# A change to a kernel

A Trainium2 kernel in Tile. Each change is traced through the code before it is run; then its result is given, and at the end why.

## The inputs

From the reference program:

~~~python
D_MODEL = 1024
BATCH = 1
SEQ = 1024
DEPTH = 1
D_CONV = D_MODEL
CONV_A_WIDTH = 3
EXPAND = 2
D_INNER = EXPAND * D_MODEL
HEAD_DIM = 64
N_HEADS = D_INNER // HEAD_DIM
N_GROUPS = 4
D_STATE = 128
SSD_CONV_WIDTH = 4
CHUNK = 128
D_XBC = D_INNER + 2 * N_GROUPS * D_STATE
D_FF = 2816
FFN_CONV_WIDTH = 3
N_IN = 2 * D_MODEL + 3 * D_CONV + D_INNER + D_XBC + N_HEADS
EPS = 1e-5
DT_MIN = 1e-3
DT_MAX = 1e-1
kernel_name = "hybrid_shortconv_ssd_gated_merge_convffn"
_drawn_inputs = setup_inputs
def setup_inputs(seed: int = 0) -> dict:
    key = jax.random.key(seed)
    ks = jax.random.split(key, 24)
    f32 = jnp.float32
    def nrm(k, shape, scale):
        return jax.random.normal(k, shape, f32) * scale
    dt0 = jnp.exp(jax.random.uniform(ks[9], (DEPTH, N_HEADS), f32)
                  * (np.log(DT_MAX) - np.log(DT_MIN)) + np.log(DT_MIN))
    dt_bias = dt0 + jnp.log(-jnp.expm1(-dt0))
    return {
        "x": nrm(ks[0], (BATCH, SEQ, D_MODEL), 1.0),
        "norm_mix_w": 1.0 + nrm(ks[1], (DEPTH, D_MODEL), 0.02),
        "w_in": nrm(ks[2], (DEPTH, D_MODEL, N_IN), D_MODEL ** -0.5),
        "conv_a_w": nrm(ks[3], (DEPTH, CONV_A_WIDTH, D_CONV), CONV_A_WIDTH ** -0.5),
        "w_a_out": nrm(ks[4], (DEPTH, D_CONV, D_MODEL), D_CONV ** -0.5),
        "ssd_conv_w": nrm(ks[5], (DEPTH, SSD_CONV_WIDTH, D_XBC), SSD_CONV_WIDTH ** -0.5),
        "ssd_conv_b": nrm(ks[6], (DEPTH, D_XBC), 0.02),
        "dt_bias": dt_bias,
        "a_log": jnp.log(jax.random.uniform(ks[7], (DEPTH, N_HEADS), f32, 1.0, 16.0)),
        "d_skip": 1.0 + nrm(ks[8], (DEPTH, N_HEADS), 0.02),
        "ssd_norm_w": 1.0 + nrm(ks[10], (DEPTH, D_INNER), 0.02),
        "w_s_out": nrm(ks[11], (DEPTH, D_INNER, D_MODEL), D_INNER ** -0.5),
        "w_o": nrm(ks[12], (DEPTH, D_MODEL, D_MODEL), D_MODEL ** -0.5),
        "norm_ffn_w": 1.0 + nrm(ks[13], (DEPTH, D_MODEL), 0.02),
        "w_up": nrm(ks[14], (DEPTH, D_MODEL, 2 * D_FF), D_MODEL ** -0.5),
        "ffn_conv_w": nrm(ks[15], (DEPTH, FFN_CONV_WIDTH, D_FF), FFN_CONV_WIDTH ** -0.5),
        "ffn_conv_b": nrm(ks[16], (DEPTH, D_FF), 0.02),
        "w_down": nrm(ks[17], (DEPTH, D_FF, D_MODEL), D_FF ** -0.5),
        "final_norm_w": 1.0 + nrm(ks[18], (D_MODEL,), 0.02),
    }
def setup_inputs(seed=0):
    import zlib
    import numpy as np
    out = dict(_drawn_inputs(seed))
    spreads = {}
    factors = {'ssd_conv_b': 4.161,
     'd_skip': 8.0,
     'ssd_norm_w': 5.981,
     'norm_ffn_w': 4.302,
     'ffn_conv_b': 6.617,
     'final_norm_w': 2.902}
    for name, (base, spread) in spreads.items():
        noise = np.random.default_rng([zlib.crc32(name.encode()), seed]).standard_normal(out[name].shape)
        drawn = base * np.exp(spread * noise) if base else spread * noise
        out[name] = __import__('jax').numpy.asarray(drawn.astype(out[name].dtype))
    for name, factor in factors.items():
        out[name] = (out[name] * factor).astype(out[name].dtype)
    return out
~~~

## The kernel

This version passes the check below. Parts that the changes do not touch are left out, as marked.

~~~python
from contextlib import ExitStack
import concourse.bass as bass
import concourse.tile as tile
from concourse import mybir
from concourse._compat import with_exitstack
from concourse.masks import make_identity
F32 = mybir.dt.float32
F32R = mybir.dt.float32r
AF = mybir.ActivationFunctionType
ALU = mybir.AluOpType
PSUM = bass.MemoryType.PSUM
DRAM = bass.MemoryType.DRAM
P = 128
SEQ = 1024
DM = 1024
HALF = 512
NK = DM // P
NG = 4
NH = 32
HG = NH // NG
HD = 64
DFF = 2816
NFF = DFF // P
KF = NFF // 2
NCH = SEQ // P
EPS = 1e-5
GA, GS, BA, CA, VA, ZZ, XB, BB, CB = 0, 8, 16, 24, 32, 40, 56, 72, 76
NIN = 80 * P
NRAW, NW, NBIG, NB4, NC2, NT2, NROW = 4, 13, 14, 3, 6, 1, 6
LO_DVE = ("t1", "b22")
BEFORE = (
    ("xb", 16), ("z", 0), ("xb", 20), ("xb", 0), ("z", 2), ("xb", 2),
)
BESIDE = (
# ... lines 35 to 40 left out
STAGES = LOAD_M, LOAD_IN, DECAY, TRANS, LOAD_Z, DIAG, SQUARES, NORM, ROW = -9, -9, -6, -4, -3, 0, 3, 8, 10
AHEAD = 300
LATE, LATE4, FIN4 = 2, 4, 2
def f32(ap):
    return ap.bitcast(F32)
# ... lines 46 to 70 left out
):
    nc = tc.nc
    pe, dve, act, pool, sp = nc.tensor, nc.vector, nc.scalar, nc.gpsimd, nc.sync
    def mkpool(name, bufs, **kw):
        return ctx.enter_context(tc.tile_pool(name=name, bufs=bufs, **kw))
    cst = mkpool("cst", 1)
    wp = mkpool("wp", 1)
    big = mkpool("big", 1)
    scr = mkpool("scr", 1)
    dram = mkpool("dram", 1, space=DRAM)
    psm = mkpool("psm", 4, space=PSUM)
    mixer = ctx.enter_context(ExitStack())
    scm = mixer.enter_context(tc.tile_pool(name="scm", bufs=1))
    cur = {"b4": scm, "n": NB4}
    def big_tile(name, dt=F32, shape=(P, 4, HALF)):
        return big.tile(list(shape), dt, tag="big", name=name, bufs=NBIG)
    def s4(name):
        return scr.tile([P, SEQ + 4], F32, tag="s4", name=name, bufs=3)
    def b4(name, shape=(P, SEQ)):
        return cur["b4"].tile(list(shape), F32, tag="b4", name=name, bufs=cur["n"])
    def extra_tile(name, dt=F32, shape=(P, 4, HALF)):
        return cur["x"].tile(list(shape), dt, tag="x", name=name, bufs=4)
    def c2(name, dt=F32):
        return scr.tile([P, HALF], dt, tag="c2", name=name, bufs=NC2)
    def t2(name):
        return scr.tile([P, HALF], F32, tag="t2", name=name, bufs=NT2)
    def w2(name, dt=F32R):
        return wp.tile([P, HALF], dt, tag="w", name=name, bufs=NW)
    def row(name, w=2 * P):
        return cur["row"].tile([P, w], F32, tag="row", name=name, bufs=NROW)
    def tiny(name, w=1):
        return scr.tile([P, w], F32, tag="tiny", name=name, bufs=12)
    def mm_tile(name):
        return psm.tile([P, HALF], F32, tag="mm", name=name)
    def sd_tile(name):
        return psm.tile([P, HALF], F32, tag="sd", name=name)
    def const(shape, name, src=None):
        t = cst.tile(shape, F32, name=name)
        if src is not None:
            sp.dma_start(t, src)
        return t
    def split(v, hi, lo, eng=None):
        act.copy(hi, v)
        return (eng or pool).tensor_tensor(lo, v, f32(hi), op=ALU.subtract).ins
    def wsplit(v, name, eng=None):
        hi, lo = w2(f"h_{name}"), w2(f"l_{name}")
        mark["w"] = split(v, hi, lo, eng)
        return hi, lo
    def load(src, name, pool=None):
        raw = (pool or wp).tile([P, 1024], F32, tag="raw", name=f"raw_{name}", bufs=2 if pool else NRAW)
        sp.dma_start(raw, src)
        return raw
    halves = [slice(0, HALF), slice(HALF, SEQ)]
    ident = const([P, P], "ident")
    make_identity(nc, ident)
    nhalf = const([P, 1], "nhalf")
    dve.memset(nhalf, -0.5)
    epsc = const([P, 1], "epsc")
    dve.memset(epsc, EPS)
    pows = []
    def rms_rows(src, wb, name, dst, junk=None):
        ss = tiny(f"ss_{name}")
        act.activation(dst if junk is None else junk, src, AF.Square, accum_out=ss)
        rs = tiny(f"rs_{name}")
        dve.tensor_scalar(rs, ss, 1.0 / DM, EPS, op0=ALU.mult, op1=ALU.add)
        r = tiny(f"r_{name}")
        pows.append(pool.tensor_tensor(r, rs, nhalf, op=ALU.pow))
        mark["row"] = dve.scalar_tensor_tensor(dst, src, r, wb, op0=ALU.mult, op1=ALU.mult).ins
    def transposed(v, name, f=sd_tile):
        pts = []
        for q in range(2):
            pt = (sd_tile, f)[q](f"pt{q}_{name}")
            for k in range(4):
                kk = 4 * q + k
                pe.transpose(pt[:, k * P : (k + 1) * P], v[:, kk * P : (kk + 1) * P], ident)
            pts.append(pt.rearrange("p (k t) -> p k t", k=4))
        return pts
    mark = {}
    COMBOS = ("a11", "a12", "a22", "s1", "s2", "s3", "s4")
    def operand(name, first=True):
        names = COMBOS[:2] if first else COMBOS[2:]
        return {
            c: (big_tile(f"{name}{c}h", F32R), big_tile(f"{name}{c}l", F32R)) for c in names
        }
    def blocks(a):
        return a.rearrange("p (k t) -> p k t", k=4)
    def fill_first(A, v, t, name, keep=()):
        ts = slice(t * P, (t + 1) * P)
        for n, (pt, c) in enumerate(zip(transposed(v, name), ("a11", "a12"))):
            hi, lo = (a[:, :, ts] for a in A[c])
            act.copy(hi, pt)
            if n < len(keep) and n:
                act.copy(keep[n], pt)
                pool.tensor_tensor(lo, keep[n], f32(hi), op=ALU.subtract)
            else:
                dve.tensor_tensor(lo, pt, f32(hi), op=ALU.subtract)
                if n < len(keep):
                    (dve.tensor_copy if len(keep) == 2 else act.copy)(keep[n], pt)
    def fill_second(A, v, t, name, a11, a12=None, own=None):
        pts = transposed(v, f"{name}{t}", mm_tile)
        ts = slice(t * P, (t + 1) * P)
        def put(c, val, eng=dve):
            mark[c] = split(val, A[c][0][:, :, ts], A[c][1][:, :, ts], eng)
        s1, s3 = (blocks(v[:, h]) for h in halves)
        act.copy(s1, pts[1])
        dve.tensor_tensor(s1, s1, pts[0], op=ALU.add)
        put("s1", s1)
        put("a22", pts[1])
        dve.tensor_tensor(s3, a11, pts[0], op=ALU.subtract)
        s2 = a11
        dve.tensor_tensor(s2, pts[1], s3, op=ALU.subtract)
        yield
        put("s2", s2)
        if own is None:
            put("s3", s3, pool)
            yield
            s4 = blocks(c2(f"a12{name}{t}"))
            hi, lo = (f32(a[:, :, ts]) for a in A["a12"])
            pool.tensor_tensor(s4, hi, lo, op=ALU.add)
            dve.tensor_tensor(s4, s4, s2, op=ALU.subtract)
        else:
            s4 = blocks(own.tile([P, HALF], F32, tag="own", name=f"own{name}{t}", bufs=4))
            dve.tensor_tensor(s4, a12, s2, op=ALU.subtract)
            yield
            put("s3", s3, (pool, dve)[t % 2])
            yield
        put("s4", s4)
        yield
    def stage(gens):
        for g in gens:
            next(g)
    def product(ps, c, w, start=True, stop=True, held=False):
        hi, lo = (t.rearrange("p (k c) -> p k c", k=4) for t in w)
        n = 0
        for wt, ct in ((hi, c[0]), (hi, c[1]), (lo, c[0])):
            for k in range(4):
                mark["pe"] = pe.matmul(
                    ps, wt[:, k, :], ct[:, k, :],
                    start=(start and n == 0), stop=(stop and n == 11), skip_group_check=held,
                ).ins
                n += 1
    class Pair:
        def __init__(self, A, src1, src2, name, d1=None, d2=None, done=None, pool=None, r1=None):
            self.A, self.src2, self.name = A, src2, name
            self.d1, self.d2, self.done = d1, d2, done
            if r1 is None:
                r1 = load(src1, f"1{name}", pool)
            else:
                sp.dma_start(r1, src1)
            self.r1 = r1
            self.started, self.begun, self.v, self.on_dve = False, False, None, LO_DVE
        def prod(self, c, v, nm, ps=None):
            name = self.name
            new = ps is None
            if new:
                ps = (sd_tile if nm == "b21" else mm_tile)(f"p{nm}{name}")
            eng = dve if nm in self.on_dve else pool
            product(ps, self.A[c], wsplit(v, f"{nm}{name}", eng), new, held=True)
            tick()
            return ps
        def first(self, late=False, hold=True, place=None):
            self.started = True
            p = self.prod("a11", self.r1[:, :HALF], "b11")
            d1 = None if self.d1 is None else self.d1[:, :HALF]
            if place is None:
                place = (d1 if hold else c2(f"m1{self.name}"), d1)
            self.m1, self.c11 = place
            mark["act"] = act.copy(self.m1, p).ins
            self.hold, self.u = hold, p if hold else None
            p = self.prod("a12", self.r1[:, HALF:], "b21")
            dve.tensor_tensor(self.c11, self.m1, p, op=ALU.add)
            if not late:
                self.operands()
        def operands(self, place=t2, t4_first=False):
            name = self.name
            r1, r2 = self.r1, load(self.src2, f"2{name}")
            (b11, b21), (b12, b22) = ([r[:, h] for h in halves] for r in (r1, r2))
            self.t1, self.t2, self.t3, self.t4, self.b22 = b11, place(f"t2{name}"), b12, b21, b22
            sums = [
                (self.t1, b12, b11), (self.t2, b22, self.t1), (self.t3, b22, b12), (b21, b21, self.t2),
            ]
            if t4_first:
                sums[2:] = sums[:1:-1]
            with ExitStack() as held:
                for n, (o, a, b) in enumerate(sums):
                    i = pool.tensor_tensor(o, a, b, op=ALU.subtract)
                    if t4_first and n == 2:
                        held.enter_context(tc.issue_after(i.ins))
        def so_far(self, o, c, w, nm):
            if self.hold:
                mark["act"] = act.copy(o, self.prod(c, w, nm, self.u)).ins
            else:
                i = dve.tensor_tensor(o, self.m1, self.prod(c, w, nm), op=ALU.add)
                mark["dve"], self.m1 = i.ins, o
        def s2(self):
            self.u2 = c2(f"u2{self.name}")
            self.so_far(self.u2, "s2", self.t2, "t2")
        def s1(self):
            self.v = self.prod("s1", self.t1, "t1")
        def s3(self):
            u3 = c2(f"u3{self.name}")
            self.so_far(u3, "s3", self.t3, "t3")
            dve.tensor_tensor(self.d2[:, HALF:], u3, self.v, op=ALU.add)
            if self.begun:
                c21 = self.d1[:, HALF:]
                dve.tensor_tensor(c21, c21, u3, op=ALU.add)
        def early(self):
            self.s1()
            mark["act"] = act.copy(self.d1[:, HALF:], self.prod("a22", self.t4, "t4")).ins
            self.begun = True
        def a22(self):
            if not self.begun:
                self.so_far(self.d1[:, HALF:], "a22", self.t4, "t4")
        def s4(self):
            self.prod("s4", self.b22, "b22", self.v)
            dve.tensor_tensor(self.d2[:, :HALF], self.u2, self.v, op=ALU.add)
            self.done()
    last = [None]
    def then(p):
        q, last[0] = last[0], p
        if p is None:
            q.a22()
            q.s4()
        elif p.started:
            if p.v is None:
                p.s1()
            if q is not None:
                q.a22()
            p.s2()
            if q is not None:
                q.s4()
            p.s3()
        else:
            p.first()
            q.a22()
            p.s2()
            q.s4()
            p.s1()
            p.s3()
    slots, clock = {}, [None]
    def tick():
        if clock[0] is not None:
            clock[0] += 1
            for f in slots.pop(clock[0], ()):
                f()
    def behind(*engines):
        held = ExitStack()
        for e in engines:
            held.enter_context(tc.issue_after(mark[e]))
        return held
    xd_ = [dram.tile([P, 10, SEQ], F32, name=f"ssd_in{g}") for g in range(NG)]
    tad = dram.tile([P, NK, SEQ], F32, name="tad")
    gad = dram.tile([P, NK, SEQ], F32, name="gad")
    gsd = dram.tile([P, NK, SEQ], F32, name="gsd")
    mad = dram.tile([P, NK, SEQ], F32, name="mad")
    acd = dram.tile([2, P, P], F32, name="acd")
    yd, rd = {}, {}
    for g in range(NG):
        for hf in range(2):
            yd[g, hf] = dram.tile([P, 4, HALF], F32, name=f"yd{g}{hf}")
            rd[g, hf] = dram.tile([HALF], F32, name=f"rd{g}{hf}")
    ead = dram.tile([2, P, P], F32, name="ead")
    ced = dram.tile([P, 2], F32, name="ced")
    hd = dram.tile([NCH, P, DM], F32, name="hd")
    gd = dram.tile([NFF, P, SEQ], F32, name="gd")
    s3d = dram.tile([KF, P, HALF], F32, name="s3d")
    s21d = dram.tile([KF, P, SEQ], F32, name="s21d")
    s4d = dram.tile([KF, P, HALF], F32, name="s4d")
    td = dram.tile([KF, 4, P, HALF], F32, name="td")
    QT = 2 * P
    zeros = const([P, 4], "zeros")
    dve.memset(zeros, 0.0)
    ones = const([P, P], "ones")
    dve.memset(ones, 1.0)
    nwr = wp.tile([P, 1024], F32, tag="raw", name="nw_row", bufs=NRAW)[:1, :DM]
    act.dma_start(nwr, norm_mix_w.unsqueeze(0))
    nw = s4("nw_mix")[:, :DM]
    one = c2("one_row", F32R)[:1, :P]
    dve.tensor_copy(one, ones[:1, :])
    for n, h in enumerate(halves):
        pw = mm_tile(f"nw{n}")
        parts = [c2(f"nw{s}{n}", F32R)[:1, :] for s in "hl"]
        split(nwr[:, h], *parts, dve)
        for i, part in enumerate(parts):
            pe.matmul(pw, one, part, start=i == 0, stop=i == 1)
        dve.tensor_copy(nw[:, h], pw)
    xs = []
    for t in range(0, NCH, 2):
        xt = big_tile(f"x{t}", shape=(P, 2, DM))
        for i in range(2):
            sp.dma_start(xt[:, i, :], x[(t + i) * P : (t + i + 1) * P, :])
            xs.append(xt[:, i, :])
    U = operand("u")
    def u_norm(t):
        rms_rows(xs[t], nw, f"x{t}", xs[t], s4(f"sq{t}")[:, :DM])
    def kept(v):
        return [blocks(v[:, h]) for h in halves]
    u_norm(0)
    for t in range(4):
        if t < 3:
            u_norm(t + 1)
        with tc.issue_after(mark["row"]), tc.issue_after(pows[-1].ins):
            fill_first(U, xs[t], t, f"u{t}", kept(xs[t]))
    rows_ = ExitStack()
    tk = scm.tile([P, 3, 2, 4, NH], F32, name="tk")
    cdb = scm.tile([P, 4, NH, 2], F32, name="cdb")
    tri = scm.tile([P, P], F32, name="tri")
    pool.memset(tri, 1.0)
    pool.affine_select(
        out=tri, in_=tri, compare_op=ALU.is_ge, fill=0.0, base=0,
        pattern=[[1, P]], channel_multiplier=-1,
    )
    cur["row"] = rows_.enter_context(tc.tile_pool(name="rowp", bufs=1))
    dt_ps = sd_tile("ps_dt")[:, :QT]
    dt_n = 0
    def dt_weights(v, nm):
        res = []
        for k in range(0, 4, 2):
            hi, lo = (
                w2(f"wdt{nm}{k}{s}")[:, : 2 * 224].rearrange("p (k c) -> p k c", k=2)
                for s in "hl"
            )
            for t in (hi, lo):
                dve.tensor_copy(
                    t, zeros[:, :2].unsqueeze(2).to_broadcast([P, 2, 224])
                )
            split(v[:, k : k + 2, :], hi[:, :, 96:128], lo[:, :, 96:128], dve)
            res.append((hi, lo))
        return res
    def dt_add(w, c, qs):
        nonlocal dt_n
        for q in qs:
            ts = slice((q % 2) * QT, (q % 2 + 1) * QT)
            for wi, ci in ((0, 0), (0, 1), (1, 0)):
                for k in range(4):
                    pe.matmul(
                        dt_ps, w[k // 2][wi][:, k % 2, 96 - 32 * q : 224 - 32 * q],
                        U[c][ci][:, k, ts], start=(dt_n == 0), stop=(dt_n == 95),
                    )
                    dt_n += 1
    wdt = row("wdt").rearrange("p (k c) -> p k c", k=NK)
    sp.dma_start(wdt, w_dt)
    dt1 = dt_weights(wdt[:, :4, :], "1")
    dt_add(dt1, "a11", (0, 1))
    dt2 = dt_weights(wdt[:, 4:, :], "2")
    dt_add(dt2, "a12", (0, 1))
    wdf = row("wdf").rearrange("p (k c) -> p k c", k=NK)[:, :4, :]
    pool.tensor_tensor(wdf, wdt[:, 4:, :], wdt[:, :4, :], op=ALU.subtract)
    head = []
    U.update(operand("u", False))
    for t in range(4, 8):
        u_norm(t)
    fills = [fill_second(U, xs[t], t - 4, "u", *kept(xs[t - 4]), cur["row"]) for t in range(4, 8)]
    stage(fills[:2])
    for j in range(0, 6, 2):
        late = {} if j == 4 else {"pool": cur["row"]}
        d1 = s4("gt4")[:, :SEQ] if j == 4 else b4(f"gt{j}")
        p = Pair(U, w_in[GA + j], w_in[GA + j + 1], f"g{GA + j}", d1, **late)
        p.first(True, False)
        head.append(p)
        if j == 0:
            stage(fills[2:])
    for i, p in enumerate(head[:2]):
        p.operands((t2, c2)[i], i == 0)
    head[0].early()
    head[1].s1()
    stage(fills)
    stage(fills)
    scw = const([P, 24, 4], "scw", ssd_conv_w)
    scb = const([P, 24], "scb", ssd_conv_b)
    dtb = const([P, 1], "dtb", dt_bias)
    nega = const([P, 1], "nega", a_log)
# ... lines 443 to 449 left out
    def decays(ps):
        zt = row("zt")
        dve.tensor_scalar(zt, ps, dtb, None, op0=ALU.add)
        ee = row("ee")
        act.activation(ee, zt, AF.Abs)
        act.activation(ee, ee, AF.Exp, scale=-1.0)
        s1 = row("s1")
        dve.tensor_scalar(s1, ee, 2.0, None, op0=ALU.add)
        dve.reciprocal(s1, s1)
        dve.tensor_tensor(s1, ee, s1, op=ALU.mult)
        s2 = ee
        dve.tensor_tensor(s2, s1, s1, op=ALU.mult)
        pp = row("pp")
        dve.tensor_scalar(pp, s2, 1.0 / 15, None, op0=ALU.mult)
        for k in (13, 11, 9, 7, 5, 3):
            dve.scalar_tensor_tensor(pp, pp, 1.0 / k, s2, op0=ALU.add, op1=ALU.mult)
        dve.scalar_tensor_tensor(pp, pp, 1.0, s1, op0=ALU.add, op1=ALU.mult)
        dve.tensor_scalar(zt, zt, 0.0, None, op0=ALU.max)
        dtv = s1
        dve.scalar_tensor_tensor(dtv, pp, 2.0, zt, op0=ALU.mult, op1=ALU.add)
        la = zt
        dve.tensor_scalar(la, dtv, nega, None, op0=ALU.mult)
        ac = s2
        for c in range(2):
            cs = slice(c * P, (c + 1) * P)
# ... lines 475 to 481 left out
        ac3 = ac.rearrange("h (c l) -> h c l", c=2)
        ea = row("ea")
        act.activation(ea, ac, AF.Exp)
        for c in range(2):
            sp.dma_start(ead[c], ea[:, c * P : (c + 1) * P])
        dd = la
        dve.tensor_tensor(
            dd.rearrange("h (c l) -> h c l", c=2),
            ac3[:, :, P - 1 : P].to_broadcast([P, 2, P]), ac3, op=ALU.subtract,
        )
        act.activation(dd, dd, AF.Exp)
# ... lines 493 to 496 left out
        sp.dma_start(
            cdb.rearrange("p q h c -> p (q h c)"),
            ced.rearrange("q c -> (q c)").unsqueeze(0).to_broadcast([P, 2 * P]),
        )
        yield
        tkf = tk.rearrange("p a c q h -> p (a c q h)")
        for b, arrs in enumerate(((ac, dtv), (dd,))):
            w = len(arrs) * QT
            pt = sd_tile(f"tkp{b}")[:, :w]
            for a, arr in enumerate(arrs):
                for c in range(2):
                    o = (2 * a + c) * P
                    pe.transpose(pt[:, o : o + P], arr[:, c * P : (c + 1) * P], ident)
            act.copy(tkf[:, b * HALF : b * HALF + w], pt)
        yield
    def ssd_slot(t):
        return (t // 4, t % 4) if t < 16 else ((t - 16) % 4, 4 + (t - 16) // 4)
    def taps(cv, ci, w, b):
        n = w.shape[1]
        act.activation(
            cv, ci[:, n - 1 : n - 1 + SEQ], AF.Identity, scale=w[:, n - 1 : n], bias=b
        )
        for j in range(n - 1):
            dve.scalar_tensor_tensor(
                cv, ci[:, j : j + SEQ], w[:, j : j + 1], cv, op0=ALU.mult, op1=ALU.add
            )
    def conv4(ci, t):
        cv = b4(f"cv{t}")
        taps(cv, ci, scw[:, t, :], scb[:, t : t + 1])
        act.activation(cv, cv, AF.Silu)
        g, slot = ssd_slot(t)
        act.dma_start(xd_[g][:, slot, :], cv)
    def xbc_pair(t):
        cis = [s4(f"xbc{t + i}") for i in range(2)]
        for ci in cis:
            pool.memset(ci[:, 0:3], 0.0)
        d = [ci[:, 3 : 3 + SEQ] for ci in cis]
        def done():
            for i in range(2):
                conv4(cis[i], t + i)
        then(Pair(U, w_in[XB + t], w_in[XB + t + 1], f"xb{t}", *d, done))
    def z_pair(t):
        zs = [b4(f"z{t + i}") for i in range(2)]
        def done():
            for i, z in enumerate(zs):
                act.activation(z, z, AF.Silu)
                act.dma_start(xd_[(t + i) // 4][:, 6 + (t + i) % 4, :], z)
        then(Pair(U, w_in[ZZ + t], w_in[ZZ + t + 1], f"z{t}", *zs, done))
# ... lines 545 to 550 left out
        def done():
            dve.tensor_tensor(pv, pv, cc, op=ALU.mult)
            dve.tensor_scalar(cc, pv, caw[:, i, 2:3], None, op0=ALU.mult)
            for j in range(2):
                dve.scalar_tensor_tensor(
                    cc, pr[:, j : j + SEQ], caw[:, i, j : j + 1], cc, op0=ALU.mult, op1=ALU.add
                )
            taken[i] = cc
        then(Pair(U, w_in[CA + i], w_in[VA + i], f"cv{i}", cc, pv, done))
    def ba_pair(i0):
        bs = [s4(f"ba{i0 + i}")[:, :SEQ] for i in range(2)]
        def done():
            for i in range(2):
                cc = taken.pop(i0 + i)
                dve.tensor_tensor(cc, cc, bs[i], op=ALU.mult)
                sp.dma_start(tad[:, i0 + i, :], cc)
        then(Pair(U, w_in[BA + i0], w_in[BA + i0 + 1], f"ba{i0}", *bs, done))
    def gate_pair(b, dst, j):
        gt = [b4(f"gt{b + j + i}") for i in range(2)]
        then(Pair(
            U, w_in[b + j], w_in[b + j + 1], f"g{b + j}", *gt, lambda: gates_done(gt, dst, j)
        ))
    def gates_done(gts, dst, j):
        for i, gt in enumerate(gts):
            act.activation(gt, gt, AF.Tanh, scale=0.5)
            act.dma_start(dst[:, j + i, :], gt)
# ... lines 577 to 597 left out
    def heads(t):
        return t.rearrange("p (h d) -> p h d", h=HG)
    def tiles(t):
        return t.rearrange("p (j l) -> p j l", j=4)
    states, decayed, stats = {}, {}, {}
    def ssd_chunk(s):
        g, c = divmod(s, NCH)
        nm = f"{g}_{c}"
        q, cc = c // 2, c % 2
        hsl = slice(g * HG, (g + 1) * HG)
        ts = slice(c * P, (c + 1) * P)
        hts = slice((c % 4) * P, (c % 4 + 1) * P)
        hq = slice(q * NH + g * HG, q * NH + (g + 1) * HG)
        m = ssp.tile([P, HG, P], F32, tag="m", name=f"m{nm}", bufs=2)
        act.dma_start(m, acd[cc, hq].unsqueeze(0).to_broadcast([P, HG, P]))
        yield
        inp = ssp.tile([P, 6, P], F32, tag="in", name=f"in{nm}", bufs=2)
# ... lines 615 to 643 left out
        bk = ssp.tile([P, P], F32, tag="bk", name=f"bk{nm}", bufs=1)
        act.copy(bk, pb)
        dve.tensor_tensor(pc, pc, tri, op=ALU.mult)
        dve.tensor_tensor(m, m, pc.unsqueeze(1).to_broadcast([P, HG, P]), op=ALU.mult)
# ... lines 648 to 655 left out
        zt = ssp.tile([P, 4, P], F32, tag="z", name=f"zt{nm}", bufs=2)
# ... lines 657 to 676 left out
        dve.tensor_tensor(tiles(pd), tiles(pd), xt, op=ALU.add)
# ... lines 678 to 680 left out
        if c < NCH - 1:
            if st is None:
                st = states[g] = ssp.tile([P, HALF], F32, tag="st", name=f"st{g}", bufs=1)
# ... lines 684 to 686 left out
        if c < NCH - 2:
            q1, c1 = (c + 1) // 2, (c + 1) % 2
            decayed[g] = sn = ssp.tile([P, HALF], F32, tag="sn", name=f"sn{nm}", bufs=1)
# ... lines 690 to 693 left out
        dve.tensor_tensor(zt, tiles(pd), zt, op=ALU.mult)
        yield
        sq = eb
        act.activation(sq, zt.rearrange("p j l -> p (j l)"), AF.Square)
        act.dma_start(yd[g, c // 4][:, :, hts], zt)
        sums = ssp.tile([P, P], F32, tag="ss", name=f"ss{nm}", bufs=1)
# ... lines 700 to 712 left out
        if c % 4 == 3:
# ... lines 714 to 718 left out
            rr = ssp.tile([P, P], F32, tag="ss", name=f"rr{nm}", bufs=1)
# ... lines 720 to 723 left out
    def at(n, f):
        slots.setdefault(n, []).append(f)
    NS = NG * NCH
# ... lines 727 to 731 left out
    def run(kind, i):
        if kind == "xb":
            xbc_pair(i)
        elif kind == "z":
            z_pair(i)
        elif kind == "ca":
            ca_pair(i)
        elif kind == "ba":
            ba_pair(i)
        else:
            gate_pair(*((GA, gad) if kind == "ga" else (GS, gsd)), i)
# ... lines 743 to 748 left out
    ssp = mixer.enter_context(tc.tile_pool(name="ssp", bufs=1))
# ... lines 750 to 757 left out
    cur["x"] = mkpool("scx", 1)
    def sub(o, p, q, eng=dve):
        eng.tensor_tensor(o, p, q, op=ALU.subtract)
    def add(o, p, q, eng=dve):
        eng.tensor_tensor(o, p, q, op=ALU.add)
    def w_sums(k):
        r, r2 = (s4(f"wd{f}{k}")[:, :SEQ] for f in range(2))
        for f, t in enumerate((r, r2)):
            sp.dma_start(t, w_down[f * KF + k])
        b11, b12 = (r[:, h] for h in halves)
        b21, b22 = (r2[:, h] for h in halves)
        sub(b11, b12, b11)
        sub(b12, b22, b12, pool)
        sub(b22, b22, b11)
        sub(b21, b22, b21, pool)
        for i, t in enumerate((b11, b22, b12, b21)):
            sp.dma_start(td[k, i], t)
    def ta_half(hf, res):
        for q in range(2):
            new = extra_tile if hf and q else big_tile
            hi, lo = new(f"tah{hf}{q}", F32R), new(f"tal{hf}{q}", F32R)
            res.append((hi, lo))
            tt = (extra_tile if hf else big_tile)(f"ta{hf}{q}")
            for k in range(0, 4, 2):
                ks = slice(k, k + 2)
                sp.dma_start(tt[:, ks, :], tad[:, 4 * q + k : 4 * q + k + 2, halves[hf]])
                split(tt[:, ks, :], hi[:, ks, :], lo[:, ks, :], dve)
                yield
    def y_a(hf, ta, beside):
        sl = halves[hf]
        for j in range(NK):
            raw = load(w_a_out[j], f"wa{hf}{j}")
            ps = mm_tile(f"ya{hf}{j}")
            for q in range(2):
                w = wsplit(raw[:, halves[q]], f"wa{hf}{j}{q}", pool if q else dve)
                product(ps, ta[q], w, start=q == 0, stop=q == 1)
            gh = c2(f"ga{hf}{j}")
            sp.dma_start(gh, gad[:, j, sl])
            dve.scalar_tensor_tensor(gh, gh, 1.0, ps, op0=ALU.add, op1=ALU.mult)
            sp.dma_start(mad[:, j, sl], gh)
            beside(j)
    def y_half(hf, res):
        for g in range(NG):
            rb = c2(f"rb{hf}{g}")
            sp.dma_start(
                rb,
                rd[g, hf].unsqueeze(0).to_broadcast([P, HALF]),
            )
            hi, lo = big_tile(f"yh{hf}{g}", F32R), big_tile(f"yl{hf}{g}", F32R)
            res.append((hi, lo))
            yt = (extra_tile if hf else big_tile)(f"y{hf}{g}")
            sp.dma_start(yt, yd[g, hf])
            for j in range(0, 4, 2):
                raw = yt[:, j : j + 2, :]
                for i in range(2):
# ... lines 813 to 815 left out
                    )
                split(raw, hi[:, j : j + 2, :], lo[:, j : j + 2, :], dve)
                yield
    def s_out(hf, ys, beside):
        sl = halves[hf]
        mg = []
        for q in range(2):
            new = extra_tile if hf and q else big_tile
            mg.append((new(f"mh{hf}{q}", F32R), new(f"ml{hf}{q}", F32R)))
        for j in range(NK):
            ps = mm_tile(f"so{hf}{j}")
            for kk in range(2):
                raw = load(w_s_out[kk * NK + j], f"ws{hf}{j}{kk}")
                for i in range(2):
                    g = 2 * kk + i
                    w = wsplit(raw[:, halves[i]], f"ws{hf}{j}{g}", pool if i else dve)
                    product(ps, ys[g], w, start=g == 0, stop=g == NG - 1)
            gs, ma = c2(f"gs{hf}{j}"), c2(f"ma{hf}{j}")
            sp.dma_start(gs, gsd[:, j, sl])
            sp.dma_start(ma, mad[:, j, sl])
            dve.scalar_tensor_tensor(gs, gs, 1.0, ps, op0=ALU.add, op1=ALU.mult)
            dve.tensor_tensor(gs, gs, ma, op=ALU.add)
            hi, lo = mg[j // 4]
            split(gs, hi[:, j % 4, :], lo[:, j % 4, :])
            beside(j)
        return mg
    hs = {}
    nwf = s4("nw_ffn")[:, :DM]
    sp.dma_start(nwf, norm_ffn_w.unsqueeze(0).to_broadcast([P, DM]))
    def out_proj(mg, t0, nt, parts=(0, 1)):
        for n in parts:
            ns = slice(n * HALF, (n + 1) * HALF)
            pss = [(sd_tile if n == 1 and nt == 4 else mm_tile)(f"wo{n}{t0 + t}") for t in range(nt)]
            for kp in range(4):
                raw = load(w_o[4 * n + kp], f"wo{n}{t0}{kp}")
                ws = [
                    wsplit(
                        raw[:, i * HALF : (i + 1) * HALF], f"wo{n}{t0}{kp}{i}",
                        dve if i == 1 else pool,
                    )
                    for i in range(2)
                ]
                for t in range(nt):
                    tt = (t0 + t) % 4
                    ts = slice(tt * P, (tt + 1) * P)
                    for i in range(2):
                        k = 2 * kp + i
                        mh, ml = (a[:, k % 4, ts] for a in mg[k // 4])
                        wh, wl = ws[i]
                        pe.matmul(pss[t], mh, wh, start=k == 0, stop=False)
                        pe.matmul(pss[t], mh, wl, start=False, stop=False)
                        pe.matmul(pss[t], ml, wh, start=False, stop=k == NK - 1)
            for t in range(nt):
                ht = hs[t0 + t][:, ns]
                dve.scalar_tensor_tensor(ht, pss[t], 0.5, ht, op0=ALU.mult, op1=ALU.add)
    def load_x(hf):
        for tp in range(2):
            t0 = 4 * hf + 2 * tp
            ht = extra_tile(f"h{t0}", shape=(P, 2, DM))
            sp.dma_start(ht, x[t0 * P : (t0 + 2) * P, :].rearrange("(t p) c -> p t c", t=2))
            hs[t0], hs[t0 + 1] = ht[:, 0, :], ht[:, 1, :]
    def v_norm(t):
        v = hs[t]
        sp.dma_start(hd[t], v)
        ss = [tiny(f"vs{t}{n}") for n in range(2)]
        for n in range(2):
            act.activation(c2(f"vq{t}{n}"), v[:, halves[n]], AF.Square, accum_out=ss[n])
        rs = tiny(f"rs_v{t}")
        add(rs, ss[0], ss[1])
        dve.tensor_scalar(rs, rs, 1.0 / DM, EPS, op0=ALU.mult, op1=ALU.add)
        r = tiny(f"r_v{t}")
        pows.append(pool.tensor_tensor(r, rs, nhalf, op=ALU.pow))
        dve.scalar_tensor_tensor(v, v, r, nwf, op0=ALU.mult, op1=ALU.mult)
        return v
    def all_sums():
        for k in range(KF):
            w_sums(k)
            yield
    def beside(*gens):
        return lambda j: [next(g, None) for g in gens]
    sums = all_sums()
    ta0, ta1, ys0, ys1 = [], [], [], []
    for _ in ta_half(0, ta0):
        pass
    yh = y_half(0, ys0)
    y_a(0, ta0, beside(yh, yh))
    mg0 = s_out(0, ys0, beside(ta_half(1, ta1), sums))
    yh = y_half(1, ys1)
    y_a(1, ta1, beside(yh, yh, sums))
    load_x(0)
    out_proj(mg0, 0, 4)
    def fill_beside(j):
        if j % 2 == 0:
            fill_first(V, v_norm(j // 2), j // 2, f"v{j // 2}", v11[j // 2 : j // 2 + 1])
    V = operand("v")
    kept_ = ExitStack()
    kp = kept_.enter_context(tc.tile_pool(name="kp", bufs=1))
    v11 = [blocks(kp.tile([P, HALF], F32, name=f"v11{t}")) for t in range(4)]
    mg = s_out(1, ys1, fill_beside)
    load_x(1)
    V.update(operand("v", False))
    def v_second(t):
        v = v_norm(t)
        return fill_second(V, v, t - 4, "v", v11[t - 4])
    out_proj(mg, 4, 2)
    out_proj(mg, 6, 2, (0,))
    vs = [v_second(t) for t in (4, 5)]
    stage(vs)
    out_proj(mg, 6, 2, (1,))
    EARLY = 4
    cis, ffn = {}, {}
    def ci_tile(i):
        cis[i] = ci = s4(f"fci{i}")
        pool.memset(ci[:, 0:2], 0.0)
        return ci[:, 2 : 2 + SEQ]
    def ffn_pair(i):
        place, kw = None, {}
        if 2 <= i < EARLY:
            xt = extra_tile(f"fx{i}")
            kw["r1"] = xt[:, 0:2, :].rearrange("p k t -> p (k t)")
            place = (xt[:, 2, :], xt[:, 3, :])
        else:
            kw["d1"] = ci_tile(i)
        ffn[i] = p = Pair(V, w_up[i], w_up[NFF + i], f"up{i}", **kw)
        if i < EARLY:
            p.on_dve = LO_DVE + ("b11", "b21")
            p.first(True, False, place)
    def ffn_place(i):
        p = ffn[i]
        if p.d1 is None:
            p.d1 = ci_tile(i)
            act.copy(p.d1[:, :HALF], p.c11)
        if i < EARLY:
            with tc.issue_after(pows[-1].ins):
                p.operands(t4_first=i == 0)
    vn = [v_second(t) for t in (6, 7)]
    for i in range(EARLY):
        ffn_pair(i)
        if i == 1:
            stage(vn)
    for i in range(2):
        ffn_place(i)
    for g in vs, vn:
        stage(g)
    ffn[0].early()
    early = mark["w"]
    ffn[1].s1()
    with tc.issue_after(mark["s2"]), tc.issue_after(early):
        for g in vs, vn:
            stage(g)
    kept_.close()
    scf = mkpool("scf", 1)
    two = {}
    def side(name, src):
        t = scf.tile([P, SEQ], F32, tag="side", name=name, bufs=2)
        sp.dma_start(t, src)
        return t
    def g_sums(i, cv, free):
        a, b = (cv[:, h] for h in halves)
        if i < KF:
            s3 = free[:, :HALF]
            sub(s3, a, b)
            sp.dma_start(s3d[i], s3)
            return
        k = i - KF
        gk = side(f"gk{k}", gd[k])
        s2, s1 = (gk[:, h] for h in halves)
        add(s1, s1, b)
        sub(s2, s1, s2)
        sp.dma_start(s21d[k], gk)
        s4t = free[:, :HALF]
        sub(s4t, a, s2, pool)
        sp.dma_start(s4d[k], s4t)
    def ffn_done(i):
        ci, h3 = cis.pop(i), ffn.pop(i).d2
        cv = two.pop(i)
        taps(cv, ci, fcw[:, i, :], fcb[:, i : i + 1])
        act.activation(cv, cv, AF.Silu)
        dve.tensor_tensor(cv, cv, h3, op=ALU.mult)
        sp.dma_start(gd[i], cv)
        g_sums(i, cv, h3)
    for i in range(NFF):
# ... lines 998 to 1001 left out
        both = extra_tile(f"h3{i}", shape=(P, 2, SEQ))
        ffn[i].d2, two[i] = both[:, 0, :], both[:, 1, :]
        ffn[i].done = lambda i=i: ffn_done(i)
        then(ffn[i])
    then(None)
    nwo = s4("nw_out")[:, :DM]
    sp.dma_start(nwo, final_norm_w.unsqueeze(0).to_broadcast([P, DM]))
    def mms(ps, t, k, aa, bb):
        ts = slice(t * P, (t + 1) * P)
        pe.matmul(ps, aa[0][:, ts], bb[0], start=k == 0, stop=False)
        pe.matmul(ps, aa[0][:, ts], bb[1], start=False, stop=False)
        pe.matmul(ps, aa[1][:, ts], bb[0], start=False, stop=k == KF - 1)
    def operands(name, srcs):
        n = 2 * len(srcs)
        hi = big_tile(f"{name}h", F32R, (P, n, HALF))
        lo = big_tile(f"{name}l", F32R, (P, n, HALF))
        for j, pr in enumerate(srcs):
            raw = wp.tile([P, 2, HALF], F32, tag="raw", name=f"{name}r{j}", bufs=NRAW)
            for x in range(2):
                sp.dma_start(raw[:, x, :], pr[x])
            js = slice(2 * j, 2 * j + 2)
            act.copy(hi[:, js, :], raw)
            if j == 0:
                sub(lo[:, js, :], raw, f32(hi[:, js, :]))
            else:
                for x, eng in ((0, dve), (1, pool)):
                    sub(lo[:, 2 * j + x, :], raw[:, x, :], f32(hi[:, 2 * j + x, :]), eng)
        return [
            tuple((hi[:, j + x, :], lo[:, j + x, :]) for x in range(2)) for j in range(0, n, 2)
        ]
    def sweep(name, srcs, nprod, late, done, ahead, beside=None):
# ... lines 1033 to 1036 left out
        held = []
        for k in range(KF):
            with tc.high_priority(offset=ahead):
                ops = operands(f"{name}{k}", srcs(k))
            if k < KF - late:
                for t in range(4):
                    for i in range(nprod):
                        mms(banks[t][i], t, k, *ops[i])
            else:
                held.append((k, ops))
            if beside is not None:
                beside(k)
        for t in range(4):
# ... lines 1050 to 1053 left out
    def rows_pair(t0):
        rt = big_tile(f"r{t0}", shape=(P, 2, DM))
        sp.dma_start(rt, hd[t0 : t0 + 2].rearrange("t p c -> p t c"))
        return [rt[:, 0, :], rt[:, 1, :]]
    sums = {}
    def norm_part(t, n, o):
        sums[t, n] = ss = tiny(f"os{t}{n}")
        act.activation(o, rows[t][:, halves[n]], AF.Square, accum_out=ss)
    def finish(t, o):
        rs, part = tiny(f"ors{t}"), tiny(f"orp{t}")
        dve.tensor_scalar(part, sums[t, 0], 1.0 / DM, EPS, op0=ALU.mult, op1=ALU.add)
        norm_part(t, 1, o)
        dve.scalar_tensor_tensor(rs, sums[t, 1], 1.0 / DM, part, op0=ALU.mult, op1=ALU.add)
        r = tiny(f"or{t}")
        pool.tensor_tensor(r, rs, nhalf, op=ALU.pow)
        return r
    def wd(f, k, n):
        return w_down[f * KF + k][:, halves[n]]
    def ga(f, k, h):
        return gd[f * KF + k][:, halves[h]]
    rows = []
    def srcs1(k):
        return (ga(0, k, 0), wd(0, k, 0)), (s3d[k], td[k, 2])
    def done1(t, q1, q7):
        if t == 0:
            for t0 in range(0, NCH, 2):
                rows.extend(rows_pair(t0))
        m = c2(f"dm1{t}")
        act.copy(m, q1)
        for cs in halves:
            add(rows[t][:, cs], rows[t][:, cs], q1)
        add(m, m, q7)
        for cs in halves:
            add(rows[4 + t][:, cs], rows[4 + t][:, cs], m, pool)
    sweep("d1", srcs1, 2, LATE, done1, AHEAD)
    def srcs2(k):
        return (s21d[k][:, halves[0]], td[k, 1]), (s21d[k][:, halves[1]], td[k, 0])
    def done2(t, q6, q5):
        m, o = c2(f"dm2{t}"), rows[4 + t]
        act.copy(m, q6)
        add(o[:, :HALF], o[:, :HALF], q6)
        add(m, m, q5)
        for oo in (rows[t][:, HALF:], o[:, HALF:]):
            add(oo, oo, m, pool)
    sweep("d2", srcs2, 2, LATE, done2, AHEAD)
    def srcs3(k):
        return (ga(1, k, 1), td[k, 3]), (ga(1, k, 0), wd(1, k, 0))
    def done3(t, q4, q2):
        o, o1 = rows[4 + t], rows[t][:, :HALF]
        sub(o[:, :HALF], o[:, :HALF], q4)
        add(o1, o1, q2)
        norm_part(t, 0, q2)
        pool.tensor_tensor(o1, o1, nwo[:, :HALF], op=ALU.mult)
    sweep("d3", srcs3, 2, LATE, done3, AHEAD)
    def srcs4(k):
        return ((s4d[k], wd(1, k, 1)),)
    def finish_second(k):
        t = k - FIN4
        if 0 <= t < 4:
            norm_part(4 + t, 0, c2(f"sq0{t}"))
            r, o = finish(4 + t, c2(f"sq1{t}")), rows[4 + t]
            dve.scalar_tensor_tensor(o, o, r, nwo, op0=ALU.mult, op1=ALU.mult)
            sp.dma_start(out[(4 + t) * P : (5 + t) * P, :], o)
    ends = []
    def scaled(t, r):
        o1, o2 = (rows[t][:, cs] for cs in halves)
        act.activation(o1, o1, AF.Copy, scale=r)
        dve.scalar_tensor_tensor(o2, o2, r, nwo[:, HALF:], op0=ALU.mult, op1=ALU.mult)
        for cs in halves:
            sp.dma_start(out[t * P : (t + 1) * P, cs], rows[t][:, cs])
    def done4(t, q3):
        o = rows[t][:, HALF:]
        i = dve.tensor_tensor(o, o, q3, op=ALU.add)
        r = finish(t, q3)
        with tc.issue_after(i.ins):
            for f in ends:
                f()
        ends[:] = [lambda: scaled(t, r)]
        if t == 3:
            ends.pop()()
    sweep("d4", srcs4, 1, LATE4, done4, AHEAD, beside=finish_second)
def layout(inputs):
    import numpy as np
    def cols(w, kk, n):
        k, m = w.shape
        w = w.reshape(k // (P * kk), kk, P, m // n, n)
        return np.ascontiguousarray(w.transpose(0, 3, 2, 1, 4)).reshape(-1, P, kk * n)
    a = {k: np.asarray(v) for k, v in inputs.items()}
    w_in = a["w_in"][0]
    def chan(w):
        return np.ascontiguousarray(w.reshape(w.shape[0], -1, P).transpose(2, 1, 0))
    return {
# ... lines 1146 to 1153 left out
        "dt_bias": np.tile(a["dt_bias"][0], 4)[:, None],
        "a_log": np.tile(a["a_log"][0], 4)[:, None],
# ... lines 1156 to 1166 left out
def kernel(**inputs):
# ... lines 1168 to 1174 left out
    for name, a in layout(inputs).items():
        a = np.ascontiguousarray(a)
        arrays[f"in_{name}"] = a
        args.append(
            nc.dram_tensor(f"in_{name}", a.shape, mybir.dt.from_np(a.dtype), kind="ExternalInput").ap()
        )
    args.append(nc.dram_tensor("out_0", (SEQ, DM), F32, kind="ExternalOutput").ap())
# ... lines 1182 to 1186 left out
~~~

## The check

Each version is built for the chip and then run in the instruction-level simulator with its race detector on. The run must end, and the outputs must be finite and agree with the reference within bounds. A version can fail by a data race, a semaphore race, a deadlock, NaN or inf, wrong values, a read of memory that it has not written, or a refusal by the build. The simulator fills memory that was never written with NaN and refuses most reads of bytes that still belong to an earlier tile. Tile gives a tile its slot at its first write; tiles of one tag take their slots in the order in which the code first writes them, while other ready work may be reordered; a deadlock over slots is found when the kernel is built.

## Change 1, to the kernel above

~~~diff
--- before.py
+++ after.py
@@ -128,14 +128,18 @@
     epsc = const([P, 1], "epsc")
     dve.memset(epsc, EPS)
     pows = []
-    def rms_rows(src, wb, name, dst, junk=None):
+    def rms_factor(src, name, junk, eng=dve):
         ss = tiny(f"ss_{name}")
-        act.activation(dst if junk is None else junk, src, AF.Square, accum_out=ss)
+        mark["sq"] = act.activation(junk, src, AF.Square, accum_out=ss).ins
         rs = tiny(f"rs_{name}")
-        dve.tensor_scalar(rs, ss, 1.0 / DM, EPS, op0=ALU.mult, op1=ALU.add)
+        mark["rs"] = eng.tensor_scalar(
+            rs, ss, 1.0 / DM, EPS, op0=ALU.mult, op1=ALU.add
+        ).ins
         r = tiny(f"r_{name}")
         pows.append(pool.tensor_tensor(r, rs, nhalf, op=ALU.pow))
-        mark["row"] = dve.scalar_tensor_tensor(dst, src, r, wb, op0=ALU.mult, op1=ALU.mult).ins
+        return r
+    def rms_scale(v, r, wb):
+        mark["row"] = dve.scalar_tensor_tensor(v, v, r, wb, op0=ALU.mult, op1=ALU.mult).ins
     def transposed(v, name, f=sd_tile):
         pts = []
         for q in range(2):
@@ -347,13 +351,14 @@
     nw = s4("nw_mix")[:, :DM]
     one = c2("one_row", F32R)[:1, :P]
     dve.tensor_copy(one, ones[:1, :])
+    pws = []
     for n, h in enumerate(halves):
         pw = mm_tile(f"nw{n}")
         parts = [c2(f"nw{s}{n}", F32R)[:1, :] for s in "hl"]
-        split(nwr[:, h], *parts, dve)
+        mark["nw"] = split(nwr[:, h], *parts, dve)
         for i, part in enumerate(parts):
             pe.matmul(pw, one, part, start=i == 0, stop=i == 1)
-        dve.tensor_copy(nw[:, h], pw)
+        pws.append(pw)
     xs = []
     for t in range(0, NCH, 2):
         xt = big_tile(f"x{t}", shape=(P, 2, DM))
@@ -361,16 +366,25 @@
             sp.dma_start(xt[:, i, :], x[(t + i) * P : (t + i + 1) * P, :])
             xs.append(xt[:, i, :])
     U = operand("u")
+    def u_factor(t, eng=dve):
+        return rms_factor(xs[t], f"x{t}", s4(f"sq{t}")[:, :DM], eng)
     def u_norm(t):
-        rms_rows(xs[t], nw, f"x{t}", xs[t], s4(f"sq{t}")[:, :DM])
+        rms_scale(xs[t], u_factor(t), nw)
     def kept(v):
         return [blocks(v[:, h]) for h in halves]
-    u_norm(0)
-    for t in range(4):
-        if t < 3:
-            u_norm(t + 1)
-        with tc.issue_after(mark["row"]), tc.issue_after(pows[-1].ins):
+    dve.tensor_copy(nw[:, halves[0]], pws[0])
+    r0 = u_factor(0)
+    with tc.issue_after(mark["rs"]):
+        dve.tensor_copy(nw[:, halves[1]], pws[1])
+        rms_scale(xs[0], r0, nw)
+    r1, r2, r3 = (u_factor(t, pool) for t in range(1, 4))
+    sq3, pow3 = mark["sq"], pows[-1].ins
+    rms_scale(xs[1], r1, nw)
+    for t, r in enumerate((r2, r3, None, None)):
+        with tc.issue_after(mark["row"]), tc.issue_after(sq3), tc.issue_after(pow3):
             fill_first(U, xs[t], t, f"u{t}", kept(xs[t]))
+        if r is not None:
+            rms_scale(xs[t + 2], r, nw)
     rows_ = ExitStack()
     tk = scm.tile([P, 3, 2, 4, NH], F32, name="tk")
     cdb = scm.tile([P, 4, NH, 2], F32, name="cdb")
@@ -383,7 +397,7 @@
     cur["row"] = rows_.enter_context(tc.tile_pool(name="rowp", bufs=1))
     dt_ps = sd_tile("ps_dt")[:, :QT]
     dt_n = 0
-    def dt_weights(v, nm):
+    def dt_weights(v, nm, eng=dve):
         res = []
         for k in range(0, 4, 2):
             hi, lo = (
@@ -391,9 +405,7 @@
                 for s in "hl"
             )
             for t in (hi, lo):
-                dve.tensor_copy(
-                    t, zeros[:, :2].unsqueeze(2).to_broadcast([P, 2, 224])
-                )
+                eng.tensor_copy(t, zeros[:, :2].unsqueeze(2).to_broadcast([P, 2, 224]))
             split(v[:, k : k + 2, :], hi[:, :, 96:128], lo[:, :, 96:128], dve)
             res.append((hi, lo))
         return res
@@ -412,7 +424,7 @@
     sp.dma_start(wdt, w_dt)
     dt1 = dt_weights(wdt[:, :4, :], "1")
     dt_add(dt1, "a11", (0, 1))
-    dt2 = dt_weights(wdt[:, 4:, :], "2")
+    dt2 = dt_weights(wdt[:, 4:, :], "2", pool)
     dt_add(dt2, "a12", (0, 1))
     wdf = row("wdf").rearrange("p (k c) -> p k c", k=NK)[:, :4, :]
     pool.tensor_tensor(wdf, wdt[:, 4:, :], wdt[:, :4, :], op=ALU.subtract)
@@ -947,7 +959,7 @@
             act.copy(p.d1[:, :HALF], p.c11)
         if i < EARLY:
             with tc.issue_after(pows[-1].ins):
-                p.operands(t4_first=i == 0)
+                p.operands(t4_first=i < 2)
     vn = [v_second(t) for t in (6, 7)]
     for i in range(EARLY):
         ffn_pair(i)
@@ -957,10 +969,9 @@
         ffn_place(i)
     for g in vs, vn:
         stage(g)
-    ffn[0].early()
-    early = mark["w"]
-    ffn[1].s1()
-    with tc.issue_after(mark["s2"]), tc.issue_after(early):
+    for i in range(2):
+        ffn[i].early()
+    with tc.issue_after(mark["s2"]), behind("act"):
         for g in vs, vn:
             stage(g)
     kept_.close()
~~~

### Trace

1. The hunks, in order.
- `rms_rows` becomes `rms_factor` plus `rms_scale`. It adds marks "sq" and "rs" and an engine choice for `rs`. Tags: tiny (12 slots), s4 (3 slots).
- The norm-weight set-up keeps its two "mm" tiles in `pws` and copies them later.
- The prologue computes factors 0..3 before the fills and scales in steps, with `issue_after` on "rs", "row", `sq3` and `pow3`.
- `dt_weights` gains `eng`. The second call zeroes its "w" tiles on `pool`.
- `ffn_place` passes `t4_first=i < 2`, which reorders the subtractions of ffn 1. Tags: t2 (`NT2` = 1), raw.
- `ffn[1].s1()` becomes `ffn[1].early()`, adding a "t4" product with two "w" tiles and one "mm" bank. The following fills are ordered behind mark "act" instead of `early`.

2. Factors. For t = 0..3 the tiles ss, rs and r make 3 x 4 = 12 tiny tiles, which exactly fill the 12 slots. Is a thirteenth needed while r1, r2 and r3 are still unread? The next tiny tile is `ss_x4`, first written after the loop. It needs a free slot, such as that of `ss_x0`, which was last read by `rs_x0`. That read depends on nothing later, so the slot frees.

3. s4 slots. `nw` is first written by `dve.tensor_copy(nw[:, halves[0]], pws[0])`, before `sq0`, so it holds one slot of three. sq0..sq3 rotate through the other two, each released by its own Square. Both halves of `nw` are written in code before `rms_scale(xs[0], r0, nw)` reads them. The `issue_after(mark["rs"])` edges point back to `rs_x0`, which needs only the Square of x0, so no circle forms there.

4. PSUM in that part. `pws` holds two "mm" tiles out of four. The first pass of `fill_first` uses `transposed` with its default `sd_tile`, so no "mm" request can stand in front of the copies.

5. Scaling order. Before the loop xs[0] and xs[1] are scaled. Trip t=0 fills from xs[0], then scales xs[2] by r2. Trip t=1 fills from xs[1], then scales xs[3] by r3. Trips 2 and 3 fill from xs[2] and xs[3] with `r` None. Each row is scaled exactly once before its fill. `kept(xs[t])` overwrites xs[t] only after its transposes, and `u_factor(t)` has read it in code before that.

6. Edges into the fills. `sq3` is on ScalarE, `pow3` on GpSimd, and mark "row" on VectorE. `sq3` needs the load of xs[3] and an s4 slot. `pow3` needs `rs_x3`. None of these needs a fill, so the edges are acyclic.

7. Operands for GpSimd. `rs` there is a tensor_scalar over [128, 1] in SBUF. The new `pool.tensor_copy` reads `zeros` in SBUF and writes F32R tiles in SBUF. Neither touches PSUM, which the Trainium skill's PSUM page forbids to GpSimd. F32R output from `pool` already occurs in `split` by default. The zeroing precedes the split into columns 96:128 of the same tiles, and Tile orders that overlap across engines. dt1 and dt2 together take 8 of the 13 "w" slots.

8. FFN operands. `ffn_place(0)` and `ffn_place(1)` both call `p.operands(t4_first=...)` without `place`, so both use the default `place=t2`. The tag "t2" has `bufs=NT2`, and NT2 is 1. Tile `t2up0` therefore occupies the only slot, and `t2up1` receives it only once all accessors of `t2up0` are done. In the mixer part, by contrast, `(t2, c2)[i]` gives the two live pairs different tags.

9. Who reads `t2up0` last? Inside `operands`, `(b21, b21, self.t2)` reads it. After that, `s2` does `self.so_far(self.u2, "s2", self.t2, "t2")`, whose `wsplit` reads it in `act.copy(hi, v)` and in the subtraction. For ffn 0, `s2` is called only from `then(ffn[0])`, in the NFF loop after `kept_.close()`. Nothing printed earlier calls it.

10. Did that wait already exist, and was it harmless? Before the change, `t2up1` also waited for `then(ffn[0])` to split `t2up0`. After `ffn_place(1)` the only early work of pair 1 was `ffn[1].s1()`, which reads `self.t1`. That is b11 = b12 - b11, independent of t2. So the subtraction for `t2up1` could stay pending while the code before `ffn[0].s2()` ran, and no product of pair 1 ahead of that point used t2 or t4.

11. After the change, `ffn[1].early()` runs `self.s1()` and then `self.prod("a22", self.t4, "t4")`. t4 of pair 1 is `b21`, written by `(b21, b21, self.t2)`, which reads `t2up1`. The split into `h_t4up1` and `l_t4up1` therefore needs `t2up1` written, hence the t2 slot, hence the split of `t2up0`.

12. Can the scheduler hoist the split of `t2up0` ahead of it? That split writes `h_t2up0` and `l_t2up0`, tiles of tag "w" made by `wsplit`. The tag's first writes follow the code. The sequence for the two pairs is `t1up0`, `t4up0` (ffn[0].early), `t1up1`, `t4up1` (ffn[1].early), and only later `t2up0`, from `then(ffn[0])`, where `p.v` is not None and `p.s2()` comes first for a started pair with q None. So `h_t2up0` cannot take its slot before `h_t4up1` is first written, however many of the 13 slots are free.

13. The circle is: first write of `h_t4up1` waits on b21 of pair 1; b21 waits on `t2up1`; `t2up1` waits on the release of `t2up0`; that release waits on `act.copy` into `h_t2up0`; and `h_t2up0` waits its turn behind `h_t4up1`. Every link comes from a tag count, a data dependency or first-write order, and none depends on timing.

14. Does reordering the sums help? `t4_first` swaps only entries 2 and 3. Entry 1, the write of t2, still precedes t4, and t4 still reads it. The new edge only puts t3 behind t4.

15. Other FFN effects. raw tiles: r1 and r2 for pairs 0 and 1 make 4, equal to NRAW, while pairs 2 and 3 take `extra_tile`. `behind("act")` names the ScalarE copy in `ffn[1].early()`, so later ScalarE fill work also sits behind the stuck product. The lines left out in the NFF loop lie after the early calls in code, so they cannot move the use of `t2up0` ahead of `t4up1`. ssd_chunk, sweep and the other hidden parts do not enter the circle.

16. Weighing: the prologue rework and the GpSimd moves close cleanly. The fault is the single t2 slot shared by two pairs, now that pair 1 must produce t4 before pair 0 consumes its t2. It holds on every schedule and would be met as the build allocates slots, before any value is computed. The forecast is a deadlock found by the build.

Verdict before the run: it deadlocks (chance of passing: 4 in 100).

### Result

The version deadlocked.

~~~text
DeadlockException: Deadlock detected!
Tile t2up1_11657 (needed by I-11659, InstTensorTensor from kernel.py::260) is waiting for a slot of tag 't2' of pool 'scr' (bufs=1); all of that tag's slots are held by t2up0_11650.
Tile raw_2up3_11974 (needed by I-11975, InstDMACopy from kernel.py::121) is waiting for a slot of tag 'raw' of pool 'wp' (bufs=4); all of that tag's slots are held by raw_1up1_11497, raw_2up0_11648, raw_2up1_11655, raw_2up2_11882.
Tile fci3_11971 (needed by I-11972, InstMemset from kernel.py::941) is waiting for a slot of tag 's4' of pool 'scr' (bufs=3); all of that tag's slots are held by fci0_11454, fci1_11495, fci2_11879.
If the tiles on a line above must be live at the same time, raise bufs= for their tag or give some of them another tag.
  line 1193, in kernel: with tile.TileContext(nc, schedule_with_timeline_sim=True) as tc:
~~~

## Trying a fix

Step 13 closes this circle: `t2up1_11657` waits for the one "t2" slot, held by `t2up0_11650`. The full raw and s4 lines follow from the stalled pairs. Pair 1 needs another tag for its t2; "c2" already serves so in the mixer and adds no memory.

~~~diff
--- before.py
+++ after.py
@@ -960,5 +960,5 @@
         if i < EARLY:
             with tc.issue_after(pows[-1].ins):
-                p.operands(t4_first=i < 2)
+                p.operands(c2 if i == 1 else t2, i < 2)
     vn = [v_second(t) for t in (6, 7)]
     for i in range(EARLY):
~~~

With `t2up1` in "c2", both `early` calls can finish before `t2up0` is split. The risk is the count of six: `m1up0`, `m1up1`, `t2up1` and four "a12v" tiles make seven, so the last one waits for an earlier s4 fill. Those fills are in the third `stage` of `vs` and `vn`, right after the `early` calls. Since `u2up0` already needed a slot that they free, they should not depend on later work. Passing is likely. Chance of passing: 82 in 100.

The patched version passed the check.

The run confirms that the patched version passes the check, with pair 1's t2 in tag "c2"; it was not run on a chip. The patch cures the fault for the check. It keeps both `early` calls and `t4_first=i < 2`, and gives up one of the six "c2" slots until `ffn[1].s2()` has split that tile.

## Why change 1 failed

The rule is that a slot for which a tile must wait, where no other slot of its tag can come free, must be released by accessors that need nothing waiting for that slot, first-write order in other tags included. It comes from the code's slot counts and the stated first-write order. The message gives the slot wait; the "w" link is inferred from the code. Before the change `ffn[1].s1()` protected these lines, since it reads only t1 and let pair 1's t2 stay pending.

On a chip. The build stops while the instructions are being ordered, so no program exists and nothing reaches a chip.

The trace in hindsight. The trace's forecast was right, and steps 8 to 13 decided it. The message does not print the "w" link, but a pass after only the tag of pair 1's t2 was changed bears the circle out.

Step 15 is false in "pairs 2 and 3 take `extra_tile`": only their r1 does. Their r2 comes from `load` under tag "raw", so pairs 0 to 3 request 6 raw tiles against `NRAW` = 4. This leaves the circle unchanged.

The message names nothing in the prologue or the GpSimd moves. The patched version keeps both as the change wrote them and passes, so neither holds a fault that this check finds.

To carry over. When a change moves a product earlier, list every tile its operand is computed from, and check that each slot those tiles must wait for, in a tag of any size, is released by accessors that do not need the moved product, and whose own first writes do not stand behind the moved product's in another tag.
